# A change to a kernel

A Trainium2 kernel in Tile. Each change is traced through the code before it is run; then its result is given, and at the end why.

## The inputs

From the reference program:

~~~python
D_MODEL = 1024
BATCH = 1
SEQ = 512
DEPTH = 2
GRID_W = 64
CTX_LEN = 256
N_BRANCH = 4
BRANCH_W = D_MODEL // 2
CONV_W = 3
MLSTM_HEADS = 4
MLSTM_HD = BRANCH_W // MLSTM_HEADS
MLSTM_CHUNK = 64
POOL_WINDOWS = (2, 4, 8, 16)
POOL_GW = BRANCH_W // len(POOL_WINDOWS)
ATT_HEAD_DIM = 64
ATT_Q_HEADS = BRANCH_W // ATT_HEAD_DIM
ATT_KV_HEADS = 2
ATT_WINDOW = 128
ATT_BLOCK = 128
ROPE_BASE = 10000.0
SC_W = BRANCH_W
D_FF = 2816
EPS = 1e-6
SPLITS = (BRANCH_W, BRANCH_W, BRANCH_W, BRANCH_W, 4 * MLSTM_HEADS,
          BRANCH_W,
          ATT_Q_HEADS * ATT_HEAD_DIM, ATT_KV_HEADS * ATT_HEAD_DIM, ATT_KV_HEADS * ATT_HEAD_DIM,
          SC_W, SC_W, SC_W,
          N_BRANCH * D_MODEL)
IN_WIDTH = sum(SPLITS)
kernel_name = 'hybrid_mlstm_pool_swa_conv_diffusion_block'
_drawn_inputs = setup_inputs
def setup_inputs(seed: int = 0) -> dict:
    key = jax.random.key(seed)
    ks = jax.random.split(key, 20)
    D = D_MODEL
    nrm = lambda k, shape, s: jax.random.normal(k, shape, jnp.float32) * s
    x = nrm(ks[0], (BATCH, SEQ, D), 1.0)
    c = nrm(ks[1], (BATCH, D), 1.0)
    ctx = nrm(ks[2], (BATCH, CTX_LEN, D), 1.0)
    c_ctx = nrm(ks[3], (D,), 1.0)
    w_mod = nrm(ks[4], (DEPTH, D, 6 * D), 0.5 * D ** -0.5)
    b_mod = nrm(ks[5], (DEPTH, 6 * D), 0.01)
    norm_g = 1.0 + nrm(ks[6], (DEPTH, 4, D), 0.05)
    w_in = nrm(ks[7], (DEPTH, D, IN_WIDTH), D ** -0.5)
    mlstm_qk_conv = nrm(ks[8], (DEPTH, CONV_W, 2 * BRANCH_W), CONV_W ** -0.5)
    in_bias = nrm(ks[9], (DEPTH, 2, MLSTM_HEADS), 0.1)
    f_bias = jnp.linspace(3.0, 6.0, MLSTM_HEADS)[None, None] + nrm(ks[10], (DEPTH, 2, MLSTM_HEADS), 0.1)
    mlstm_gate_bias = jnp.concatenate([in_bias, f_bias], axis=1)
    pool_w = nrm(ks[11], (DEPTH, len(POOL_WINDOWS), POOL_GW, POOL_GW), POOL_GW ** -0.5)
    pool_scale = 1.0 + nrm(ks[12], (DEPTH, BRANCH_W), 0.05)
    attn_sink = nrm(ks[13], (DEPTH, ATT_Q_HEADS), 0.5)
    sconv_w = nrm(ks[14], (DEPTH, CONV_W, SC_W), CONV_W ** -0.5)
    w_branch = nrm(ks[15], (DEPTH, N_BRANCH, BRANCH_W, D), BRANCH_W ** -0.5)
    w_out = nrm(ks[16], (DEPTH, D, D), D ** -0.5)
    ffn_up = nrm(ks[17], (DEPTH, D, 2 * D_FF), D ** -0.5)
    ffn_conv = nrm(ks[18], (DEPTH, CONV_W, 2 * D_FF), CONV_W ** -0.5)
    ffn_down = nrm(ks[19], (DEPTH, D_FF, D), D_FF ** -0.5)
    return {'x': x, 'c': c, 'ctx': ctx, 'c_ctx': c_ctx, 'w_mod': w_mod, 'b_mod': b_mod, 'norm_g': norm_g,
            'w_in': w_in, 'mlstm_qk_conv': mlstm_qk_conv, 'mlstm_gate_bias': mlstm_gate_bias,
            'pool_w': pool_w, 'pool_scale': pool_scale, 'attn_sink': attn_sink, 'sconv_w': sconv_w,
            'w_branch': w_branch, 'w_out': w_out, 'ffn_up': ffn_up, 'ffn_conv': ffn_conv, 'ffn_down': ffn_down}
def setup_inputs(seed=0):
    import zlib
    import numpy as np
    out = dict(_drawn_inputs(seed))
    spreads = {}
    factors = {}
    for name, (base, spread) in spreads.items():
        noise = np.random.default_rng([zlib.crc32(name.encode()), seed]).standard_normal(out[name].shape)
        drawn = base * np.exp(spread * noise) if base else spread * noise
        out[name] = jnp.asarray(drawn.astype(out[name].dtype))
    for name, factor in factors.items():
        out[name] = (out[name] * factor).astype(out[name].dtype)
    return out
~~~

## The kernel

This version passes the check below. Parts that the changes do not touch are left out, as marked.

~~~python
import math
from itertools import cycle
from contextlib import ExitStack
import concourse.bass as bass
import concourse.tile as tile
from concourse import mybir
from concourse.bass import ds, ts
from concourse._compat import with_exitstack
F32 = mybir.dt.float32
F32R = mybir.dt.float32r
AF = mybir.ActivationFunctionType
ALU = mybir.AluOpType
AX = mybir.AxisListType
PSUM = bass.MemoryType.PSUM
P = 128
ARENA = 121 * 256
RATE_GATES = (1, 1.2)
RATE_MOD = 0.25
FIRST_GATES = (9, 18)
GATE_STOPS = (8, 16)
KV_CUT = (512, 256)
EDGES = ((0, 3, 6, 9, 12, 15, 17, 22), (0, 4, 8, 12, 15, 18, 22))
DOWN_ROWS = (5, 4)
DOWN_AHEAD = (2, 1)
D = 1024
KC = 8
TX = 512
TC = 256
T = 768
NT = 6
HM = 4
DFF = 2816
NF = DFF // P
EPS = 1e-6
O_Q, O_K, O_V, O_O, O_G, O_P = 0, 512, 1024, 1536, 2048, 2064
O_AQ, O_AK, O_AV = 2576, 3088, 3216
O_S9, O_S10, O_S11, O_BG = 3344, 3856, 4368, 4880
@with_exitstack
def block_kernel(
    ctx: ExitStack,
    tc: tile.TileContext,
    x,
    c,
    ctx_in,
    c_ctx,
    w_mod,
    b_mod,
    norm_g,
    w_in,
    qk_conv,
    gate_bias,
    pool_w,
    pool_scale,
    attn_sink,
# ... lines 55 to 66 left out
):
    nc = tc.nc
    PE, ACT, DVE, POOL = nc.tensor, nc.scalar, nc.vector, nc.gpsimd
    uid = [0]
    def nm(s):
        uid[0] += 1
        return f"{s}_{uid[0]}"
    def pool(name, side):
        return tc.alloc_tile_pool(name=nm(name), bufs=1, side=side)
    def t(p, shape, tag, dt=F32, bufs=1):
        return p.tile(shape, dt, tag=tag, name=nm(tag), bufs=bufs)
    class Arena:
        def __init__(self, base, words):
            self.base = base
            self.free = [[0, words, 0]]
            self.clock = 0
        def take(self, n, top=False):
            n = (n + 7) // 8 * 8
            if top:
# ... lines 86 to 90 left out
                return off, n
            best = None
            runs, i = [], 0
            while i < len(self.free):
                k = i
                while k + 1 < len(self.free) and self.free[k][0] + self.free[k][1] == self.free[k + 1][0]:
                    k += 1
                runs.append((i, k, sum(f[1] for f in self.free[i : k + 1])))
                i = k + 1
            for i0, k0, run in runs:
                for i in range(i0, k0 + 1):
                    size, age = 0, 0
                    for k in range(i, k0 + 1):
                        size += self.free[k][1]
                        age = max(age, self.free[k][2])
                        if size >= n:
                            inside = self.free[i][0] > self.free[i0][0]
                            key = (inside, run > n, run, age)
                            if best is None or key < best[0]:
                                best = (key, i, k)
                            break
            if best is None:
                raise MemoryError(f"arena: {n} of {sum(f[1] for f in self.free)} words")
            _, i, k = best
            off = self.free[i][0]
            end = off + n
            rest = [[max(f[0], end), f[0] + f[1] - max(f[0], end), f[2]] for f in self.free[i : k + 1]]
            self.free[i : k + 1] = [f for f in rest if f[1] > 0]
            return off, n
        def give(self, off, n):
            self.clock += 1
            self.free.append([off, n, self.clock])
            self.free.sort()
    class Pool:
        def __init__(self, top=False):
            self.tags = {}
            self.top = top
        def tile(self, shape, dt, tag, name=None, bufs=1):
            n = math.prod(shape[1:])
            slots = self.tags.setdefault(tag, [])
            if len(slots) < bufs:
                s = arena.take(n, self.top)
            else:
                s = slots.pop(0)
                assert s[1] >= n, tag
            slots.append(s)
            return at(name, shape, dt, arena.base + 4 * s[0])
        def place(self, tag):
            return arena.base + 4 * self.tags[tag][-1][0]
        def release(self, *tags):
            for tg in tags or list(self.tags):
                for s in self.tags.pop(tg):
                    arena.give(*s)
    RAW, WH = 5, 3
    words = 2 * KC * T + (RAW + WH) * 1024 + ARENA
    nc.alloc_sbuf_tensor("slab", [P, words], F32)
    base = nc.sbuf_base - 4 * words
    perm = pool("perm", "left")
    def at(name, shape, dt, off):
        return nc.alloc_sbuf_tensor_at(nm(name), shape, dt, offset=off).ap()
    UH = at("UH", [P, KC, T], F32R, base)
    UL = at("UL", [P, KC, T], F32R, base + 4 * KC * T)
    ring = base + 8 * KC * T
    arena = Arena(ring + 4096 * (RAW + WH), ARENA)
    slots = {
        "raw": [ring + 4096 * i for i in range(RAW)],
        "wh": [ring + 4096 * (RAW + i) for i in range(WH)],
    }
    def slot(kind):
        s = slots[kind].pop(0)
        slots[kind].append(s)
        return s
    def more_slots(raw):
        for _ in range(raw):
            slots["raw"].append(arena.base + 4 * arena.take(1024)[0])
    ps_ = {"mm": 2, "b2": 1, "b1": 2, "pool": tc.alloc_tile_pool(name="psum", bufs=1, space=PSUM)}
    def pst(tag, w):
        return ps_["pool"].tile([P, w], F32, tag=tag, name=nm(tag), bufs=ps_[tag])
    def mm():
        return pst("mm", 1024)
    def b2():
        return pst("b2", 1024)
    def b1():
        return pst("b1", 512)
    def small(tag, n, bufs):
        return perm.tile([P, n], F32, tag=tag, name=nm(tag), bufs=bufs)
    crow = t(perm, [16, P], "crow")
    nc.sync.dma_start(crow[0:8, :], c.rearrange("o (k q) -> (o k) q", q=P))
    nc.scalar.dma_start(crow[8:16, :], c_ctx.rearrange("(k q) -> k q", q=P))
    ident = t(perm, [P, P], "ident")
    nc.scalar.dma_start(ident, k_ident)
    mhalf = t(perm, [P, 1], "mhalf")
    POOL.memset(mhalf, -0.5)
    sel = t(perm, [P, 2, 2], "sel")
    POOL.memset(sel, 0.0)
    POOL.memset(sel[:, 0, 0:1], 1.0)
    POOL.memset(sel[:, 1, 1:2], 1.0)
    selr = t(perm, [P, 2, 2], "selr", F32R)
    ACT.copy(selr, sel)
    lnc = t(perm, [P, 1], "lnc")
    POOL.memset(lnc, -0.5 * math.log(P) - 2.0 * math.log(2.0))
    one = t(perm, [P, 1], "one")
    POOL.memset(one, 1.0)
    warm = t(perm, [P, 1], "warm")
    ACT.activation(warm, one, AF.Tanh)
# ... lines 196 to 201 left out
    DVE.scalar_tensor_tensor(cth, cth, 1.0, cc, op0=ALU.add, op1=ALU.mult)
    sc = t(perm, [P, KC, 2], "sc")
    DVE.tensor_scalar(sc.rearrange("p k v -> p v k"), cth, 0.5, None, op0=ALU.mult)
    gates_d = [tc.dram_tile([32, P, T if i == 0 else TX], F32, name=f"gates{i}") for i in range(2)]
    gdram = tc.dram_tile([2, 2, 2, D], F32, name="gdram")
    x1d = tc.dram_tile([T, D], F32, name="x1d")
    x2d = tc.dram_tile([T, D], F32, name="x2d")
    rows_d = [tc.dram_tile([8, 1544], F32, name=f"rows{i}") for i in range(2)]
    low = [POOL]
    def split(raw):
        raw, off = raw
        h = at("wh", [P, 1024], F32R, slot("wh"))
        lo = at("wl", [P, 1024], F32R, off)
        ACT.copy(h, raw)
        low[0].tensor_sub(lo, raw, h.bitcast(F32))
        return h, lo
    def load(src, k):
        off = slot("raw")
        raw = at("raw", [P, 1024], F32, off)
        nc.sync.dma_start(raw.rearrange("p (k c) -> p k c", k=k), src)
        return raw, off
    ahead = {}
    def wcols(l, w, col):
        if (l, col) in ahead and w.tensor.name == w_in.tensor.name:
            return ahead.pop((l, col))
        return split(load(w[:, col : col + P].rearrange("(k p) c -> p k c", p=P), KC))
    def umap(part, q):
        a, b = {0: (0, TX), 1: (TX, T), None: (0, T)}[part]
        return [(UL if q else UH)[:, k, a:b] for k in range(KC)]
    def spans(hx, hc, cut=TX):
        return ([(0, c0, c0 + cut) for c0 in range(0, TX, cut)] if hx else []) + ([(1, TX, T)] if hc else [])
    def even(hc):
        return [(None, 0, T // 2), (None, T // 2, T)] if hc else [(0, 0, TX)]
    def wide(ps, hc):
        return ps[:, TX - T // 2 : TX + T // 2] if hc else ps
# ... lines 237 to 250 left out
    def proj(*args):
        for _ in proj_steps(*args):
            pass
    def fm_steps(wts, ps, sps, stops=(), parts=1):
        u = [{sp[0]: umap(sp[0], q) for sp in sps} for q in range(2)]
        return proj_steps(ps, *wts, u[0], u[1], KC, lambda i: i * P, sps, stops, parts)
    def fm(l, w, col, hc, place=mm):
        wts = wcols(l, w, col)
        ps = wide(place(), hc)
        for _ in fm_steps(wts, ps, even(hc)):
            pass
        return ps
    def fms(l, w, cols, cut, on, mid):
# ... lines 264 to 267 left out
        for i, sp in enumerate(sps):
# ... lines 269 to 271 left out
            for wt, ps, (col, hc) in zip(wts, pss, cols):
                if sp[0] == 1 and not hc:
                    continue
                for _ in fm_steps(wt, ps, [sp], range(0, 24, 4), 2 if l == 0 and col < 4880 else 1):
                    if n >= on:
                        next(mid, None)
                n += 1
        return pss
    def params(l, q):
        prow = perm.tile([P, P], F32, tag="prow", name=nm("prow"), bufs=1)
# ... lines 282 to 288 left out
        pc = perm.tile([P, 120], F32, tag="pcol", name=nm("pcol"), bufs=2)
        DVE.tensor_copy(pc, ps[:, 0:120])
        sk = perm.tile([P, 8], F32, tag="sink", name=nm("sink"), bufs=2)
        q.dma_start(sk, attn_sink[l].partition_broadcast(P))
        return pc, sk
    def conv_params(l):
        fc = perm.tile([P, 132], F32, tag="fcol", name=nm("fcol"), bufs=2)
        fr = ffn_conv[l].rearrange("n (k q) -> (n k) q", q=P)
        for i in range(2):
            fro = perm.tile([66, P], F32, tag="prow", name=nm("frow"), bufs=1)
            nc.sync.dma_start(fro, fr[66 * i : 66 * (i + 1), :])
            ps = b1()
            PE.transpose(ps[:, 0:66], fro, ident[0:66, 0:66])
            DVE.tensor_copy(fc[:, 66 * i : 66 * (i + 1)], ps[:, 0:66])
        return fc
    pcs = {}
    halves = (slice(0, D // 2), slice(D // 2, D))
    mods = [perm.tile([P, 6, KC, 2], F32, tag="mod", name=nm("mod"), bufs=2) for _ in range(2)]
    def mod_finish(l, ch, row, md, ks=slice(0, KC)):
        pc = pcs[l][0]
        ps = b1()
        for k in range(KC)[ks]:
# ... lines 311 to 314 left out
            )
        mc = mods[l][:, ch, ks]
        shape = [P, len(range(KC)[ks]), 2]
        DVE.tensor_tensor(
            mc,
            ps[:, 0:16].rearrange("p (k v) -> p k v", v=2)[:, ks],
            pc[:, ch * 8 : ch * 8 + 8][:, ks].unsqueeze(2).to_broadcast(shape),
            op=ALU.add,
        )
        if ch in (1, 4):
            g = pc[:, 48 + (0 if ch == 1 else 16) :][:, 0:8][:, ks]
            DVE.scalar_tensor_tensor(mc, mc, 1.0, g.unsqueeze(2).to_broadcast(shape), op0=ALU.add, op1=ALU.mult)
        elif ch in (2, 5):
            g = pc[:, 48 + (8 if ch == 2 else 24) :][:, 0:8]
            gc = md.tile([P, 2, KC], F32, tag="gc", name=nm("gc"), bufs=1)
            DVE.tensor_tensor(
# ... lines 331 to 334 left out
            gr = md.tile([16, P], F32, tag="gr", name=nm("gr"), bufs=1)
            DVE.tensor_copy(gr, ps2[0:16, 0:P])
            nc.sync.dma_start(gdram[l, ch // 3].rearrange("v (k q) -> (v k) q", q=P), gr)
    def mod_dve(l, ch, md):
        vs = (0, 1) if (l == 0 or ch < 2) else (0,)
        row = []
        for hf in range(2):
            acc = {v: md.tile([P, 512], F32, tag=f"macc{v}", name=nm("macc"), bufs=1) for v in vs}
            for k2 in range(4):
                mr = md.tile([P, 2, 512], F32, tag="mraw", name=nm("mraw"), bufs=2)
                nc.sync.dma_start(
                    mr,
                    w_mod[l, k2 * 256 : (k2 + 1) * 256, ch * D + hf * 512 : ch * D + (hf + 1) * 512].rearrange(
                        "(k p) c -> p k c", p=P
                    ),
                )
                for kk in range(2):
                    k = 2 * k2 + kk
                    for v in vs:
                        if k == 0:
                            DVE.tensor_scalar(acc[v], mr[:, kk], sc[:, k, v : v + 1], None, op0=ALU.mult)
                        else:
                            DVE.scalar_tensor_tensor(
                                acc[v], mr[:, kk], sc[:, k, v : v + 1], acc[v], op0=ALU.mult, op1=ALU.add
                            )
                if k2 == 1:
                    yield
            ps = b1()
            hi = at("mh", [P, 2, 512], F32R, md.place("mraw"))
            for i, v in enumerate(vs):
                lo = at("ml", [P, 512], F32R, md.place(f"macc{v}"))
                ACT.copy(hi[:, v], acc[v])
                low[0].tensor_sub(lo, acc[v], hi[:, v].bitcast(F32))
                for m in (hi[:, v], lo):
                    PE.matmul(
                        ps[0:2, :],
                        lhsT=selr[:, v, :],
                        rhs=m,
                        start=i == 0 and m is not lo,
                        stop=i == len(vs) - 1 and m is lo,
                    )
            r = md.tile([2, 512], F32, tag="mrow", name=nm("mrow"), bufs=2)
            ACT.copy(r, ps[0:2, :])
            row.append(r)
            yield
        mod_finish(l, ch, row, md)
    def mod_load(tag, ch, hf, k2, md):
        mr = md.tile([P, 2, 512], F32, tag=tag, name=nm(tag), bufs=4)
        nc.sync.dma_start(
            mr,
            w_mod[0, k2 * 256 : (k2 + 1) * 256, ch * D + hf * 512 : ch * D + (hf + 1) * 512].rearrange(
                "(k p) c -> p k c", p=P
            ),
        )
        return mr
    def mod_row(ch, hf, ps, md):
        r = md.tile([2, 512], F32, tag=f"row{ch}", name=nm("mrow"), bufs=2)
        ACT.copy(r, ps[0:2, :])
        mod_finish(0, ch, {hf: r}, md, slice(4 * hf, 4 * hf + 4))
    def mod_first(ch, hf, md):
        acc = [md.tile([P, 512], F32, tag=f"macc{v}", name=nm("macc"), bufs=1) for v in range(2)]
        for k2 in range(4):
            mr = mod_load("mraw", ch, hf, k2, md)
            for kk in range(2):
                k = 2 * k2 + kk
                for v in range(2):
                    if k == 0:
                        DVE.tensor_scalar(acc[v], mr[:, kk], sc[:, k, v : v + 1], None, op0=ALU.mult)
                    else:
                        DVE.scalar_tensor_tensor(
# ... lines 405 to 408 left out
        for v in range(2):
            PE.matmul(ps[0:2, :], lhsT=sel[:, v, :], rhs=acc[v], start=v == 0, stop=v == 1)
        mod_row(ch, hf, ps, md)
        yield
    def mod_pe(ch, hf, md):
        ps = b1()
        for k2 in range(4):
            mr = mod_load("praw", ch, hf, k2, md)
            for kk in range(2):
                k = 2 * k2 + kk
                PE.matmul(ps[0:2, :], lhsT=sc[:, k, :], rhs=mr[:, kk], start=k == 0, stop=k == KC - 1)
            yield
        mod_row(ch, hf, ps, md)
    def square(np_, ss, src):
        sq = np_.tile([P, D // 2], F32, tag="sq", name=nm("sq"), bufs=2)
        ACT.activation(sq, src, AF.Square, scale=D**-0.5, accum_out=ss)
    def rstd(s0, s1):
        ms = small("ms", 1, 6)
        POOL.tensor_scalar(ms, s0, s1, EPS, op0=ALU.add, op1=ALU.add)
        r = small("rs", 1, 6)
        POOL.tensor_tensor(r, ms, mhalf, op=ALU.pow)
        return r
    def to_u(np_, l, which, j0, xns, ks=range(KC)):
# ... lines 432 to 435 left out
        for k in ks:
# ... lines 437 to 439 left out
            tt = np_.tile([P, n], F32, tag="tt", name=nm("tt"), bufs=3)
# ... lines 441 to 446 left out
    def gains(np_, l, which, hc):
        gs = []
        for part in range(2 if hc else 1):
            g = np_.tile([P, D], F32, tag=f"gt{part}", name=nm("gt"), bufs=1)
            nc.sync.dma_start(g, gdram[l, which, part].partition_broadcast(P))
            gs.append(g)
        return gs
    def residual(np_, gs, j, y, src, v, dst, last):
        xr = np_.tile([P, D], F32, tag="xr", name=nm("xr"), bufs=2)
# ... lines 456 to 460 left out
        r = rstd(s0[:, 0:1], s0[:, 1:2])
        s1 = None if last else small("ss", 2, 8)
        for i, h in enumerate(halves):
            DVE.scalar_tensor_tensor(xr[:, h], v[:, h], r, xr[:, h], op0=ALU.mult, op1=ALU.add)
            if not last:
                square(np_, s1[:, i : i + 1], xr[:, h])
        nc.sync.dma_start(dst, xr)
        if not last:
            r = rstd(s1[:, 0:1], s1[:, 1:2])
            ACT.activation(v[:, halves[0]], xr[:, halves[0]], AF.Copy, scale=r)
            DVE.tensor_scalar(v[:, halves[1]], xr[:, halves[1]], r, None, op0=ALU.mult)
    def dwconv(dst, src, w, hc):
        n = T if hc else TX
        ACT.activation(dst[:, 0:n], src[:, 0:n], AF.Copy, scale=w[1])
        for a, b in ((0, TX),) + (((TX, T),) if hc else ()):
            DVE.scalar_tensor_tensor(
                dst[:, a + 1 : b], src[:, a : b - 1], w[0], dst[:, a + 1 : b], op0=ALU.mult, op1=ALU.add
            )
            DVE.scalar_tensor_tensor(
                dst[:, a : b - 1], src[:, a + 1 : b], w[2], dst[:, a : b - 1], op0=ALU.mult, op1=ALU.add
            )
    def gate_prep(l, gp, cols):
# ... lines 483 to 485 left out
        gl = t(gp, [P, KC, 100], "gl", F32R)
        POOL.memset(gh.bitcast(F32), 0.0)
        POOL.memset(gl.bitcast(F32), 0.0)
        brow = t(gp, [1, 100], "brow")
        POOL.memset(brow, 0.0)
        ones = t(gp, [1, 256], "ones")
        POOL.memset(ones, 1.0)
        for i, q in enumerate((0, 2, 1, 3)):
            s = graw[:, :, 4 * q : 4 * q + 4]
# ... lines 495 to 509 left out
        R = 36
        def row(tag, n=T):
            return gp.tile([R, n], F32, tag=tag, name=nm(tag), bufs=1)
        ig, lf = row("ig"), row("lf")
        for dst, p0 in ((ig, 0), (lf, 64)):
            POOL.memset(dst, 0.0)
            DVE.tensor_copy(dst[0:4, 0:TC], ps[32 * (p0 > 0) : 32 * (p0 > 0) + 4, TX:T])
            DVE.tensor_copy(dst[0:4, TC:T], ps[32 * (p0 > 0) : 32 * (p0 > 0) + 4, 0:TX])
# ... lines 518 to 522 left out
        DVE.scalar_tensor_tensor(lf, lf, 0.0, t1, op0=ALU.min, op1=ALU.subtract)
        m = row("m")
        DVE.tensor_tensor_scan(m, lf, ig, 0.0, op0=ALU.add, op1=ALU.max)
        keep = row("t1")
        POOL.memset(keep, 1.0)
        POOL.memset(keep[:, 0:T:P], 0.0)
        b = row("b")
        DVE.tensor_tensor_scan(b, keep, lf, 0.0, op0=ALU.mult, op1=ALU.add)
# ... lines 531 to 534 left out
        mp = row("mp", NT)
        POOL.memset(mp[:, 0:1], 0.0)
        DVE.tensor_copy(mp[:, 1:NT], m[:, P - 1 : T - 1 : P])
        stg = row("stg", 1544)
        dcy = row("dcy", 8)
        POOL.memset(dcy, 0.0)
        DVE.tensor_tensor(dcy[:, 0:NT], rr[:, P - 1 : T : P], mp, op=ALU.add)
        ACT.activation(stg[:, 1536:1544], dcy, AF.Exp)
        def natural(dst, src, fn):
            fn(dst[0:4, TX:T], src[0:4, 0:TC], lnc[0:4])
            fn(dst[0:4, 0:TX], src[0:4, TC:T], lnc[0:4])
            fn(dst[32:36, 0:T][:, ::-1], src[32:36, 0:T], lnc[32:36])
        POOL.memset(stg[:, 0:1536], 0.0)
        natural(stg[:, 0:T], rr, lambda o, i, b: DVE.tensor_copy(o, i))
        v3 = lambda a: a.rearrange("p (c t) -> p c t", t=P)
        t2 = row("ig")
        DVE.tensor_tensor(v3(t2), v3(rr), mp.unsqueeze(2).to_broadcast([R, NT, P]), op=ALU.add)
# ... lines 552 to 555 left out
        for i in range(3):
            n_ = row(f"nat{i}")
            POOL.memset(n_, 0.0)
            nat.append(n_)
        natural(nat[0], cs, lambda o, i, b: DVE.tensor_scalar(o, i, b, None, op0=ALU.add))
        t3 = row("lf")
        DVE.tensor_tensor(
# ... lines 563 to 575 left out
    def att_prep(l, ap):
        rope = t(ap, [P, 2, TX], "rope")
        mask = t(ap, [P, 768], "mask")
        nc.scalar.dma_start(rope, k_rope)
        (nc.sync if l == 0 else nc.scalar).dma_start(mask, k_mask)
        kh = [t(ap, [P, T], f"kh{g}", F32R) for g in range(2)]
        kl = [t(ap, [P, T], f"kl{g}", F32R) for g in range(2)]
        vv = t(ap, [P, NT, 2, P], "vv", F32R)
        return rope, mask, kh, kl, vv
    def attention(l, ap, pools, kept, ys, pc, sk, mid):
        hc = l == 0
        rope, mask, kh, kl, vv = kept
        def roped(ps, hcx):
            n = T if hcx else TX
            q = ap.tile([P, T], F32, tag="qraw", name=nm("qraw"), bufs=2)
            ACT.copy(q[:, 0:n], ps[:, 0:n])
            pr = b1()
            PE.matmul(pr, lhsT=rotm, rhs=q[:, 0:TX], start=True, stop=True)
            tmp = ap.tile([P, TX], F32, tag="rtmp", name=nm("rtmp"), bufs=1)
            DVE.tensor_mul(tmp, pr, rope[:, 1])
            DVE.tensor_mul(q[:, 0:TX], q[:, 0:TX], rope[:, 0])
            DVE.tensor_add(q[:, 0:TX], q[:, 0:TX], tmp)
            return q
        psk, psv, *psq = fms(l, w_in[l], ((O_AK, True), (O_AV, True), (O_AQ, hc)), KV_CUT[l], 0, mid)
# ... lines 600 to 607 left out
        v = ap.tile([P, T], F32, tag="qraw", name=nm("qraw"), bufs=2)
# ... lines 609 to 616 left out
        yield
        bp = pools[0]
        av_part = iter(())
        for jq in range(4):
            q = roped(psq.pop() if psq else fm(l, w_in[l], O_AQ + jq * P, hc), hc)
            n = T if hc else TX
            X = bp.tile([P, 2, T], F32R, tag="X", name=nm("X"), bufs=2)
# ... lines 624 to 630 left out
            for i in range(6 if hc else 4):
                pt = bp.tile([P, 2, 648], F32, tag="pt", name=nm("pt"), bufs=2)
# ... lines 633 to 643 left out
                for hd in range(2):
# ... lines 645 to 669 left out
                    if hd:
                        DVE.reciprocal(den, den)
                        for q in range(2):
                            DVE.tensor_scalar(pt[:, q, 0:w], pt[:, q, 0:w], den[:, q : q + 1], None, op0=ALU.mult)
                    if next(av_part, 0) is None:
                        yield
                def finish(i=i, jq=jq, g=g, kts=kts, pt=pt):
                    av = b1()
                    last = None
                    def times(k0, kk, ph, pl):
                        for r in (ph, pl):
                            for a, kt in enumerate(kk):
                                PE.matmul(
                                    av[:, 0:256],
                                    lhsT=vv[:, kt, g, :],
                                    rhs=r[:, a * 256 : a * 256 + 256],
                                    start=k0 + a == 0 and r is ph,
                                    stop=k0 + a == len(kts) - 1 and r is pl,
                                )
                    for k0 in range(0, len(kts), 2):
# ... lines 690 to 699 left out
                        ph = bp.tile([P, 512], F32R, tag="ph", name=nm("ph"), bufs=2)
                        pl = bp.tile([P, 512], F32R, tag="pl", name=nm("pl"), bufs=2)
                        ACT.copy(ph[:, 0:nn], tp[:, 0:nn])
                        DVE.tensor_sub(pl[:, 0:nn], tp[:, 0:nn], ph[:, 0:nn].bitcast(F32))
                        if last:
                            times(*last)
                        last = (k0, kk, ph, pl)
                        yield
                    times(*last)
                    lo = bp.tile([64, 256], F32, tag="avl", name=nm("avl"), bufs=1)
                    ACT.copy(lo, av[64:128, 0:256])
                    yr = bp.tile([P, P], F32, tag="yr", name=nm("yr"), bufs=2)
# ... lines 712 to 722 left out
    def mlstm_head(l, h, cols, pc, ml, ct, hml):
# ... lines 724 to 726 left out
        def conv_silu(col, f, tag, c):
            w = T if c else TX
            ps = fm(l, w_in[l], col, c)
            cv = ct.tile([P, T], F32, tag="ct", name=nm("cv"), bufs=2)
            dwconv(cv, ps, [pc[:, 80 + 8 * i + f :][:, 0:1] for i in range(3)], c)
            th = ct.tile([P, T], F32, tag="ct", name=nm("th"), bufs=2)
            ACT.activation(th[:, 0:w], cv[:, 0:w], AF.Tanh, scale=0.5)
            o = ml.tile([P, T], F32, tag=tag, name=nm(tag), bufs=1)
            DVE.scalar_tensor_tensor(o[:, 0:w], th[:, 0:w], 1.0, cv[:, 0:w], op0=ALU.add, op1=ALU.mult)
            return o
        def colap(q, j, d):
            return cols[:, j // 3, (j % 3) * 108 + q * 36 + 32 * d + h :][:, 0:1]
        k2 = conv_silu(O_K + h * P, 4 + h, "k2", True)
        ps = fm(l, w_in[l], O_V + h * P, True)
        vs = ct.tile([P, T], F32, tag="ct", name=nm("vs"), bufs=2)
        ACT.copy(vs, ps[:, 0:T])
        v1 = ml.tile([P, NT, 130], F32, tag="v1", name=nm("v1"), bufs=1)
        POOL.memset(v1[:, :, 128:129], 1.0)
        for a in range(2):
            pv = b1()
# ... lines 747 to 749 left out
        kw = [ml.tile([P, NT, P], F32, tag=f"kw{d}", name=nm("kw"), bufs=1) for d in range(2)]
        for a in range(2):
# ... lines 752 to 754 left out
            for j in range(3):
                jj = 3 * a + j
                ACT.activation(kw[0][:, jj], pk[:, j * P : (j + 1) * P], AF.Copy, scale=colap(1, jj, 0))
                DVE.tensor_scalar(kw[1][:, jj], pk[:, j * P : (j + 1) * P], colap(1, jj, 1), None, op0=ALU.mult)
        yield
        q2 = conv_silu(O_Q + h * P, h, "q2", hc)
        E = []
        ibs = []
        for d in range(2):
            rb = ml.tile([P, T], F32, tag="rb", name=nm("rb"), bufs=1)
            nc.sync.dma_start(rb, rows_d[l][4 * d + h, 0:T].partition_broadcast(P))
            e = ml.tile([P, NT, P], F32, tag=f"E{d}", name=nm("E"), bufs=1)
            for j in range(njs):
                ACT.activation(e[:, j], rb[:, j * P : (j + 1) * P], AF.Exp, bias=colap(0, j, d))
            sg = 1 if d == 0 else -1
            POOL.affine_select(
                e[:, 0:njs],
                e[:, 0:njs],
# ... lines 773 to 777 left out
            )
            E.append(e)
        yield
        for a in range(2):
# ... lines 782 to 796 left out
        hs = ml.tile([P, NT, P], F32, tag="hs", name=nm("hs"), bufs=1)
        for d in range(2):
            order = [4, 5, 0, 1, 2, 3] if d == 0 else [5, 4, 3, 2, 1, 0]
            ib = ml.tile([P, 776], F32, tag="ib", name=nm("ib"), bufs=1)
            nc.sync.dma_start(ib, rows_d[l][4 * d + h, T : T + 776].partition_broadcast(P))
            C = [None]
            for a in range(2):
# ... lines 804 to 807 left out
                for i, j in enumerate(js):
                    ci = 3 * a + i
                    cn = ml.tile([P, 129], F32, tag="C", name=nm("C"), bufs=6)
                    if ci == 0:
                        DVE.tensor_copy(cn, pu[:, 0:129])
                    else:
# ... lines 814 to 820 left out
                        )
                    C.append(cn)
            qs = ml.tile([P, T], F32, tag="qs", name=nm("qs"), bufs=1)
            POOL.tensor_mul(qs[:, 0:n], q2[:, 0:n], ib[:, 0:n])
            yield
            A = b2()
# ... lines 827 to 833 left out
            for a in range(2):
# ... lines 835 to 849 left out
                else:
                    hb = ml.tile([P, 3, P], F32, tag="rb", name=nm("hb"), bufs=1)
# ... lines 852 to 855 left out
        th = ct.tile([P, T], F32, tag="ct", name=nm("th3"), bufs=2)
# ... lines 857 to 862 left out
    def new_ys(yp, hc):
        w = T if hc else TX
        both = [[yp.tile([P, w], F32R, tag=f"y{q}", name=nm("ys"), bufs=4) for _ in range(4)] for q in range(2)]
        views = lambda a, b: [[y[:, a:b] for y in ys] for ys in both]
        return {0: views(0, TX), 1: views(TX, T) if hc else None, None: both}
    def put_ys(ys, f, src, hc):
        for part, (a, b) in enumerate(((0, TX), (TX, T))):
            if part == 1 and not hc:
                continue
            h, lo = ys[part][0][f], ys[part][1][f]
            ACT.copy(h, src[:, a:b])
            DVE.tensor_sub(lo, src[:, a:b], h.bitcast(F32))
    def gate_tile(l, nb, f, p, stops=()):
        n = T if l == 0 else TX
        wts = wcols(l, w_in[l], O_BG + nb * D + f * P)
        pg = wide(mm(), l == 0)
        yield from fm_steps(wts, pg, even(l == 0), stops)
        th = p.tile([P, T], F32, tag="th", name=nm("bth"), bufs=2 if l == 0 else 4)
        ACT.activation(th[:, 0:n], pg[:, 0:n], AF.Tanh, scale=0.5)
        yield th
    def early_gates(l, nbs, p):
        n = T if l == 0 else TX
        for nb in nbs:
            for f in range(8):
                for th in gate_tile(l, nb, f, p, GATE_STOPS):
                    if th is None:
                        yield
                nc.sync.dma_start(gates_d[l][nb * 8 + f, :, 0:n], th[:, 0:n])
                yield
    def merge(l, nb, ys, acc, ct, first, kept, last=False):
        hc = l == 0
        places = cycle((mm, mm, b2) if last else (mm,))
        n = T if hc else TX
        yh, yl = ({p: y and y[q] for p, y in ys.items()} for q in range(2))
        for f in range(8):
            if kept:
                th = ct.tile([P, T], F32, tag="th", name=nm("bth"), bufs=2 if hc else 4)
# ... lines 900 to 903 left out
            if ff == 0:
                bw = split(
                    load(w_branch[l, nb, :, f * P : (f + 2) * P].rearrange("(k p) c -> p k c", p=P), 4)
                )
            pb = wide(next(places)(), hc)
            proj(pb, bw[0], bw[1], yh, yl, 4, lambda i: i * 256 + ff * P, even(hc))
            pb = pb[:, 0:n]
            if first:
                DVE.scalar_tensor_tensor(acc[f][:, 0:n], th[:, 0:n], 1.0, pb, op0=ALU.add, op1=ALU.mult)
            else:
                DVE.scalar_tensor_tensor(pb, th[:, 0:n], 1.0, pb, op0=ALU.add, op1=ALU.mult)
                DVE.tensor_add(pb if last else acc[f][:, 0:n], acc[f][:, 0:n], pb)
            if last:
                ACT.activation(UH[:, f, 0:n], pb, AF.Copy, scale=0.5)
                DVE.scalar_tensor_tensor(
# ... lines 919 to 921 left out
    def sconv_branch(l, ys, pc, ct):
        hc = l == 0
        n = T if hc else TX
        for f in range(4):
            pss = []
            for o in (O_S10, O_S11, O_S9):
                ps = fm(l, w_in[l], o + f * P, hc)
                if o == O_S10:
                    z = ct.tile([P, T], F32, tag="pd", name=nm("z"))
                    ACT.copy(z[:, 0:n], ps[:, 0:n])
                elif o == O_S11:
                    DVE.tensor_mul(z[:, 0:n], ps[:, 0:n], z[:, 0:n])
                    cv = ct.tile([P, T], F32, tag="sa", name=nm("zc"))
# ... lines 935 to 939 left out
    def pool_branch(l, ys, pc, ct):
        hc = l == 0
        n = T if hc else TX
        WD = 816
        for g in range(4):
            ps = fm(l, w_in[l], O_P + g * P, hc)
            pd = ct.tile([P, WD], F32, tag="pd", name=nm("pd"))
            POOL.memset(pd[:, 0:16], 0.0)
            POOL.memset(pd[:, 528:544], 0.0)
            ACT.copy(pd[:, 16:528], ps[:, 0:TX])
            if hc:
                POOL.memset(pd[:, 800:816], 0.0)
                ACT.copy(pd[:, 544:800], ps[:, TX:T])
            wd = WD if hc else 544
            s = ct.tile([P, WD], F32, tag="sa", name=nm("s"))
            DVE.tensor_add(s[:, 1:wd], pd[:, 0 : wd - 1], pd[:, 1:wd])
            a, b = 1, wd
            for q in range(g):
                d = 1 << q
                s2 = ct.tile([P, WD], F32, tag=("sb", "sa")[q % 2], name=nm("s"))
                DVE.tensor_add(s2[:, a + d : b - d], s[:, a : b - 2 * d], s[:, a + 2 * d : b])
                s, a, b = s2, a + d, b - d
            iv = ct.tile([P, T], F32, tag="th", name=nm("iv"), bufs=2 if hc else 4)
# ... lines 963 to 966 left out
            def ending(g=g, iv=iv):
                pw = ct.tile([P, P], F32, tag="pw", name=nm("pw"), bufs=1)
                nc.sync.dma_start(pw, pool_w[l, g])
                yb = ct.tile([P, T], F32, tag=("sb", "sa")[g % 2], name=nm("yb"))
                for i, w in ((0, TX), (TX, TC)) if hc else ((0, TX),):
                    py = b1()
                    PE.matmul(py[:, 0:w], lhsT=pw, rhs=iv[:, i : i + w], start=True, stop=True)
                    ACT.activation(yb[:, i : i + w], py[:, 0:w], AF.Copy, scale=pc[:, 116 + g : 117 + g])
                put_ys(ys, g, yb, hc)
            if g:
                last()
            last = ending
            yield
        last()
        yield
    def run(*gens):
        live = [[g, r, 0.0] for g, r in gens]
        while live:
            for g in list(live):
                g[2] += g[1]
                while g[2] >= 1:
                    g[2] -= 1
                    try:
                        next(g[0])
                    except StopIteration:
                        live.remove(g)
                        break
    def seq(*gens):
        for g in gens:
            yield from g
    def xsrc(l, j):
        if l == 0:
            return x[0, j * P : (j + 1) * P, :] if j < 4 else ctx_in[0, (j - 4) * P : (j - 3) * P, :]
        return x2d[j * P : (j + 1) * P, :]
    n0 = Pool()
    xts = []
    def load_x(j):
        xt = n0.tile([P, D], F32, tag="x0" if j < 4 else "x1", name=nm("x0"), bufs=4)
        xts.append(xt)
        if j < 4:
            nc.sync.dma_start(xt, xsrc(0, j))
    def first(j):
        xt = xts[j]
        sq = n0.tile([P, D], F32, tag="sq", name=nm("sq"), bufs=1)
        ss = small("ss", 2, 8)
        ACT.activation(sq, xt, AF.Square, scale=D**-0.5, accum_out=ss[:, 0:1])
        r = rstd(ss[:, 0:1], 0.0)
        if j < 2:
            ACT.activation(xt, xt, AF.Copy, scale=r)
        else:
            DVE.tensor_scalar(xt, xt, r, None, op0=ALU.mult)
    def firsts():
        for j in range(4):
            yield
            load_x(j)
            first(j)
        for col in (O_AK, O_AV, O_AQ):
            ahead[0, col] = wcols(0, w_in[0], col)
        for j in (4, 5):
            load_x(j)
    pcs[0] = params(0, nc.scalar)
    for hf in range(2):
        run((mod_first(1, hf, n0), 1), (mod_pe(0, hf, n0), 1), (firsts() if hf == 0 else iter(()), 1))
        list(to_u(n0, 0, 0, 0, xts[0:4], range(4 * hf, 4 * hf + 4)))
    n0.release(*[tg for tg in n0.tags if tg not in ("x1", "sq", "tt")])
    def late():
        for j in (4, 5):
            nc.sync.dma_start(xts[j], xsrc(0, j))
            yield
        for j in (4, 5):
            first(j)
            yield
        yield from to_u(n0, 0, 0, 4, xts[4:6])
        n0.release()
    late = late()
    rotm = t(perm, [P, P], "rotm")
    nc.sync.dma_start(rotm, k_rot)
    for l in range(2):
        low[0] = POOL
        if l == 1:
            more_slots(raw=2)
        hc = l == 0
        njs = NT if hc else 4
        n = T if hc else TX
        pc, sk = pcs[l]
        yp = Pool(l == 0)
        cols = t(yp, [P, 2, 324], "cols")
        ys = new_ys(yp, hc)
        ap = Pool()
        kept = att_prep(l, ap)
        gp = Pool()
        prep = gate_prep(l, gp, cols)
        pools = []
        att = attention(l, ap, pools, kept, ys, pc, sk, late)
        gates = early_gates(l, (2, 0, 3), ap)
        for g in (att, prep) + (gates,) * FIRST_GATES[l]:
            next(g)
        list(prep)
        gp.release()
        bp = Pool()
        pools.append(bp)
        side = [(gates, RATE_GATES[l])]
        if l == 0:
            side.append((seq(*[mod_dve(0, ch, bp) for ch in (2, 4, 3, 5)]), RATE_MOD))
        run((att, 1), *side)
        bp.release()
        ap.release()
        low[0] = DVE
        mg = Pool()
        acc = [t(mg, [P, n], f"acc{f}") for f in range(8)]
        for tg in ("pd", "sa", "sb"):
            t(mg, [P, 816], tg)
        hml = [t(mg, [P, n], f"hml{f}") for f in range(4)]
        ml = Pool()
        def fills():
            yield from merge(l, 2, ys, acc, mg, True, True)
            y2 = new_ys(yp, hc)
            yield from sconv_branch(l, y2, pc, mg)
            yield from merge(l, 3, y2, acc, mg, False, True)
            y3 = new_ys(yp, hc)
            yield from pool_branch(l, y3, pc, mg)
            yield from merge(l, 1, y3, acc, mg, False, False)
        mp = Pool()
        y4 = {}
        def heads():
            for h in range(4):
                yield from mlstm_head(l, h, cols, pc, ml, mg, hml)
            ml.release()
            y4.update(new_ys(mp, hc))
            for f in range(4):
                put_ys(y4, f, hml[f], hc)
                yield
        run((heads(), 1), (fills(), 1))
        yp.release()
        mg.release("ct", "pd", "sa", "sb", "pw", *[f"hml{f}" for f in range(4)])
        wr = Pool()
        def rows(wr, w, k, bufs):
            raw, _ = load(w[k * P : (k + 1) * P, :].unsqueeze(1), 1)
            h = wr.tile([P, 1024], F32R, tag="wrh", name=nm("wrh"), bufs=bufs)
            lo = wr.tile([P, 1024], F32R, tag="wrl", name=nm("wrl"), bufs=bufs)
            ACT.copy(h, raw)
            low[0].tensor_sub(lo, raw, h.bitcast(F32))
            return h, lo
        fc = conv_params(l)
        ws = []
        if not hc:
            UH, UL = (at("U1", [P, KC, TX], F32R, base + 4 * KC * TX * i) for i in range(2))
            arena.give(-(RAW + WH) * 1024 - 2 * KC * TC, 2 * KC * TC)
        for k, _ in enumerate(merge(l, 0, y4, acc, mg, False, True, True)):
            if k < 6:
                ws.append(rows(wr, w_out[l], k, KC))
        mg.release("th")
        mp.release()
        ws += [rows(wr, w_out[l], k, KC) for k in range(len(ws), KC)]
        mg.release()
        yb = Pool()
        y = [t(yb, [P, D], f"y{j}") for j in range(njs)]
        np_ = Pool()
        gs = gains(np_, l, 0, hc)
        late = iter(())
        for j in range(njs):
            ps = mm() if j % 3 < 2 else b2()
            for k in range(KC):
                for pi, (m_, q) in enumerate(((UH, 0), (UH, 1), (UL, 0))):
                    for h in halves:
                        PE.matmul(
                            ps[:, h],
                            lhsT=m_[:, k, j * P : (j + 1) * P],
                            rhs=ws[k][q][:, h],
# ... lines 1136 to 1138 left out
            if j % 2 == 0:
                list(late)
            residual(np_, gs, j, ps, xsrc(l, j), y[j], x1d[j * P : (j + 1) * P, :], False)
            if j % 2:
                late = to_u(np_, l, 1, j - 1, y[j - 1 : j + 1])
        wr.release()
        wr = Pool()
        fp = Pool()
        if l == 1:
            more_slots(raw=4)
        ring = cycle((mm, mm, b2))
        pss = []
        def up_pair(f):
# ... lines 1152 to 1157 left out
            for q in range(2):
                ps = pss.pop(0) if pss else fm(l, ffn_up[l], cols[q], hc, lambda: next(ring)())
                cvt = fp.tile([P, T], F32, tag="cv", name=nm("fcv"), bufs=3)
                dwconv(cvt, ps, [fc[:, 44 * i + 22 * q + f :][:, 0:1] for i in range(3)], hc)
                cv.append(cvt)
            ACT.activation(cv[0][:, 0:n], cv[0][:, 0:n], AF.Silu)
            DVE.tensor_mul(cv[1][:, 0:n], cv[0][:, 0:n], cv[1][:, 0:n])
            ah = wr.tile([P, n], F32R, tag="ah", name=nm("ah"), bufs=5)
            al = wr.tile([P, n], F32R, tag="al", name=nm("al"), bufs=5)
# ... lines 1167 to 1169 left out
        def down(av, ws, j, ps, i0, i1, hs=(halves,)):
            for hh in hs:
                for i in range(i0, i1):
                    for pi, (q, r) in enumerate(((0, 0), (0, 1), (1, 0))):
                        for h in hh:
                            PE.matmul(
                                ps[:, h],
                                lhsT=av[i][q][:, j * P : (j + 1) * P],
                                rhs=ws[i][r][:, h],
                                start=pi == 0 and i == 0,
                                stop=pi == 2 and i == len(av) - 1,
                            )
        def ffn():
            edges = EDGES[l]
            pairs = [up_pair(0)]
            for g in range(len(edges) - 1):
                lo, hi = edges[g], edges[g + 1]
                while len(pairs) < hi:
                    pairs.append(up_pair(len(pairs)))
                    yield
                ws = [rows(wr, ffn_down[l], f, DOWN_ROWS[l]) for f in range(lo, hi)]
                if hi < NF:
                    pairs.append(up_pair(hi))
                    yield
                if hi == NF:
                    break
                for j in range(njs):
                    ps = next(ring)()
                    down(pairs[lo:hi], ws, j, ps, 0, hi - lo)
                    if g == 0:
                        ACT.copy(y[j], ps)
                    else:
                        DVE.tensor_add(y[j], ps, y[j])
                yield
            ffn.last = (pairs[lo:hi], ws)
        if l == 0:
            pcs[1] = params(1, nc.sync)
            up = ffn()
            for _ in range(2):
                next(up)
            run((up, 1), (seq(*[mod_dve(1, ch, fp) for ch in (1, 0, 2, 4, 3, 5)]), 1))
        else:
            run((ffn(), 1))
        fp.release()
        np_ = Pool()
        av, ws = ffn.last
        gs = gains(np_, l, 1, hc)
        late = iter(())
        pss = []
        for j in range(DOWN_AHEAD[l]):
            pss.append(next(ring)())
            down(av, ws, j, pss[j], 0, len(av) - 1)
        for j in range(njs):
            end = j == njs - 1
            if j < DOWN_AHEAD[l]:
                down(av, ws, j, pss[j], len(av) - 1, len(av))
            else:
                pss.append(next(ring)())
                down(av, ws, j, pss[j], 0, len(av), [halves[0:1], halves[1:2]] if end else [halves])
            if j % 2 == 0:
                list(late)
            for h in halves if end else [slice(0, D)]:
                DVE.tensor_add(y[j][:, h], pss[j][:, h], y[j][:, h])
            dst = x2d[j * P : (j + 1) * P, :] if l == 0 else out[0, j * P : (j + 1) * P, :]
            residual(np_, gs, j, y[j], x1d[j * P : (j + 1) * P, :], y[j], dst, l == 1)
            if l == 0 and j % 2:
                late = to_u(np_, 1, 0, j - 1, y[j - 1 : j + 1])
        if l == 0:
            def ending(np_, yb, late):
                yield from late
                np_.release()
                yb.release()
            late = ending(np_, yb, late)
            wr.release()
            np_.release("gt0", "gt1", "xr", "sq")
            yb.release(*[f"y{j}" for j in range(4)])
            continue
# ... lines 1247 to 1251 left out
_INS = [
# ... lines 1253 to 1272 left out
_OUTS = [((1, 512, 1024), "float32")]
def _constants():
# ... lines 1275 to 1289 left out
    mask = np.zeros((P, 768), f)
    i, j = np.arange(P)[:, None], np.arange(P)[None, :]
    mask[:, 256:384] = np.where(j >= i, 0.0, -1e30)
    mask[:, 512:640] = np.where(j <= i, 0.0, -1e30)
# ... lines 1294 to 1300 left out
def kernel(**inputs):
# ... lines 1302 to 1307 left out
    arrays, args = {}, []
    src = [(f"in_{n}_dram", inputs[n]) for n in _INS] + list(_constants().items())
    for name, a in src:
        a = _np.ascontiguousarray(a)
        arrays[name] = a
        args.append(nc.dram_tensor(name, a.shape, _mybir.dt.from_np(a.dtype), kind="ExternalInput").ap())
    for i, (shape, dtype) in enumerate(_OUTS):
        dt = _mybir.dt.from_np(_np.dtype(dtype))
        args.append(nc.dram_tensor(f"out_{i}_dram", shape, dt, kind="ExternalOutput").ap())
    with _tile.TileContext(nc) as tc:
# ... lines 1318 to 1322 left out
~~~

## The check

Each version is built for the chip and then run in the instruction-level simulator with its race detector on. The run must end, and the outputs must be finite and agree with the reference within bounds. A version can fail by a data race, a semaphore race, a deadlock, NaN or inf, wrong values, a read of memory that it has not written, or a refusal by the build. The simulator fills memory that was never written with NaN and refuses most reads of bytes that still belong to an earlier tile. Tile gives a tile its slot at its first write; tiles of one tag take their slots in the order in which the code first writes them, while other ready work may be reordered; a deadlock over slots is found when the kernel is built.

## Change 1, to the kernel above

~~~diff
--- before.py
+++ after.py
@@ -15,7 +15,8 @@
 P = 128
 ARENA = 121 * 256
 RATE_GATES = (1, 1.2)
-RATE_MOD = 0.25
+RATE_MOD = 0.1
+RATE_MID = 0.2
 FIRST_GATES = (9, 18)
 GATE_STOPS = (8, 16)
 KV_CUT = (512, 256)
@@ -141,6 +142,19 @@
             for tg in tags or list(self.tags):
                 for s in self.tags.pop(tg):
                     arena.give(*s)
+    class Scratch:
+        def __init__(self, **places):
+            self.places = places
+            self.last = {}
+        def tile(self, shape, dt, tag, name=None, bufs=1):
+            if tag in self.places:
+                self.last[tag] = self.places[tag].pop(0)
+                self.places[tag].append(self.last[tag])
+            else:
+                self.last[tag] = slot("raw")
+            return at(name, shape, dt, self.last[tag])
+        def place(self, tag):
+            return self.last[tag]
     RAW, WH = 5, 3
     words = 2 * KC * T + (RAW + WH) * 1024 + ARENA
     nc.alloc_sbuf_tensor("slab", [P, words], F32)
@@ -1042,7 +1056,7 @@
     rotm = t(perm, [P, P], "rotm")
     nc.sync.dma_start(rotm, k_rot)
     for l in range(2):
-        low[0] = POOL
+        low[0] = DVE
         if l == 1:
             more_slots(raw=2)
         hc = l == 0
@@ -1067,11 +1081,10 @@
         pools.append(bp)
         side = [(gates, RATE_GATES[l])]
         if l == 0:
-            side.append((seq(*[mod_dve(0, ch, bp) for ch in (2, 4, 3, 5)]), RATE_MOD))
+            side.append((mod_dve(0, 2, bp), RATE_MOD))
         run((att, 1), *side)
         bp.release()
         ap.release()
-        low[0] = DVE
         mg = Pool()
         acc = [t(mg, [P, n], f"acc{f}") for f in range(8)]
         for tg in ("pd", "sa", "sb"):
@@ -1096,7 +1109,13 @@
             for f in range(4):
                 put_ys(y4, f, hml[f], hc)
                 yield
-        run((heads(), 1), (fills(), 1))
+        side = []
+        if l == 0:
+            tmp = Scratch(
+                macc0=[mg.place("hml2")], macc1=[mg.place("hml3")], mrow=[mg.place("hml1"), mg.place("sb")]
+            )
+            side.append((seq(*[mod_dve(0, ch, tmp) for ch in (4, 3)]), RATE_MID))
+        run((heads(), 1), (fills(), 1), *side)
         yp.release()
         mg.release("ct", "pd", "sa", "sb", "pw", *[f"hml{f}" for f in range(4)])
         wr = Pool()
@@ -1207,7 +1226,7 @@
             up = ffn()
             for _ in range(2):
                 next(up)
-            run((up, 1), (seq(*[mod_dve(1, ch, fp) for ch in (1, 0, 2, 4, 3, 5)]), 1))
+            run((up, 1), (seq(mod_dve(0, 5, fp), *[mod_dve(1, ch, fp) for ch in (1, 0, 2, 4, 3, 5)]), 1.3))
         else:
             run((ffn(), 1))
         fp.release()
~~~

### Trace

1. The diff, hunk by hunk.
 - Constants: `RATE_MOD` goes from 0.25 to 0.1, and `RATE_MID = 0.2` is new.
 - `Scratch`: a pool-like class. Named tags rotate over given byte addresses; other tags take `slot("raw")`.
 - `low[0] = DVE` from the top of each layer; the later `low[0] = DVE` goes.
 - Attention phase: `mod_dve` now runs only channel 2 in `bp`.
 - Heads and fills phase, l = 0: channels 4 and 3 run as a third generator. `macc0` is at `hml2`, `macc1` at `hml3`, `mrow` alternates between `hml1` and `sb`, `mraw` is in the raw ring.
 - FFN, l = 0: `mod_dve(0, 5, fp)` goes in front of the layer-1 channels, at rate 1.3.

2. `low[0]` change. `low[0].tensor_sub(lo, raw, h.bitcast(F32))` now runs on DVE during attention. Both inputs are SBUF tiles over the same 128 partitions, so they start in the same quadrant. The Trainium skill's page on VectorE ties its hang model to two SBUF inputs in different quadrants, which does not arise here. In `mod_dve` the same subtraction uses `acc[v]` and `hi[:, v]`, both starting at partition 0. This is legal.

3. Does each modulation channel still exist before its use? `mod_first(1, …)` and `mod_pe(0, …)` make channels 1 and 0. Channel 2 ends before the attention `run` returns, because `while live` drains every generator. Its gate goes through `gdram` to `gains(np_, l, 0, hc)`, which comes later. Channels 4 and 3 end before the second `run` returns, ahead of `to_u(np_, l, 1, …)`. Channel 5 ends inside the FFN `run`, ahead of `gains(np_, l, 1, hc)`. Every channel is issued before its reader.

4. Does `Scratch` serve every tag that `mod_dve` asks for? The tags are `macc0`, `macc1`, `mraw` and `mrow`. `gc` and `gr` arise only under `elif ch in (2, 5)`, not for 4 and 3. `mraw` is [128, 2, 512], 4096 bytes per partition, exactly a raw slot. `place("mraw")` returns the most recent one, and no yield lies between the last `mraw` and `hi`, so no `load` intervenes. `macc` takes 2048 bytes inside an `hml` of 768 × 4 = 3072. Sizes and addresses close.

5. FFN placement. `fp` already gave `macc0`, `macc1`, `mraw`, `mrow` for channels 1 and 0, and `gc`, `gr` for channel 2. Channel 5 adds no new tag size there, so space does not grow.

6. Lifetimes of the borrowed places, the real question. `hml[f]` receives the output of head f and is read after all heads:

 `for f in range(4): put_ys(y4, f, hml[f], hc)`

 `Scratch` names these bytes again, so program order decides what they hold. The generator must be done with `hml1` before head 1 writes it, and with `hml2` before head 2 does. Ordering between aliased accesses cannot help: if the issue order interleaves the two uses, the later write overwrites the earlier value.

7. `mod_dve` by hand. Each half yields once at `k2 == 1` and once after `row.append(r)`: four yields per channel, eight for two, so a ninth `next` finishes. At 0.2 per round a `next` falls in rounds 5, 10, …, 45 (five additions of 0.2 reach 1.0).
 - Round 5: channel 4, half 0, k 0 to 3 accumulate in `hml2` and `hml3`.
 - Round 10: the rest of half 0; row 0 is written to `hml1`.
 - Round 15: half 1 starts, accumulating in `hml2` and `hml3`.
 - Round 20: half 1 ends; row 1 goes to `sb`.
 - Round 25: `mod_finish` for channel 4 takes both rows; channel 3 half 0 starts.
 - Round 30: row 0 of channel 3 goes to `hml1`. Round 35: half 1 starts. Round 40: row 1 goes to `sb`. Round 45: `mod_finish` for channel 3.

8. When do the heads write? Let N be the yields of one `mlstm_head`. `heads` comes first in each round, so head h issues its last segment in round N(h+1)+1. Visible yields are one after `kw`, one after `E`, and one per direction after `qs`: N is at least 4. More may lie in the unseen lines of the loops. The line that writes `hml[h]` is left out; the argument `hml` and its place in `put_ys` show that head h fills it, and `hs` is complete only after the direction loop, so the write belongs in the tail.
 - N = 4: head 1 ends in round 9, head 2 in round 13, head 3 in round 17. The row goes into `hml1` in round 10 and the accumulators into `hml2` in round 15, while `put_ys` reads from round 17 on. Head outputs are destroyed.
 - N = 8: head 1 ends in round 17, between the row write of round 10 and its read in round 25, so channel 4's scale row is replaced. Head 2 ends in round 25 and head 3 in round 33; `macc0` is then rewritten in rounds 25, 30, 35 and 40, over `hml2`. The reads come in rounds 33 to 36.
 - N = 12: head 1 ends in round 25, and row 0 of channel 3 overwrites `hml1` in round 30, before the read at about round 49. Head 2 ends in round 37; `macc0` is written in round 40.
 Safety for `hml1` needs 2N + 1 above 45, so N of at least 23.

9. Can N be 23? `heads` and `fills` share rate 1. In `fills`, `merge` runs eight times for each of three branches, `sconv_branch` has four trips, and `pool_branch` has five visible yields. With one yield per trip that is about 33 rounds. A head of 23 yields would make 92 rounds. The exact counts lie in lines left out, so N stays an estimate, but the visible structure of a head (loops of `a` and two directions) points far below 23.

10. `sb`: the `pool_branch` steps write `sb` for g of 1 and above. Row 1 lives over rounds 20 to 25 and 40 to 45, and pooling at about rounds 21 to 25 would overwrite channel 4's row as well. That is a second way to wrong modulation, dependent on the same hidden counts.

11. Kind of failure. The overwritten data are finite: partial modulation sums, rows or head outputs. Does anything become unordered? Both users lie in the same slab and the kernel already shares arena bytes under new names at the same addresses, so accesses are ordered in issue order and the result is a stable wrong value. Do unwritten bytes get read? `put_ys` reads tiles fully written by the heads, then partly overwritten with written data. No.

12. Forecast. The other hunks close. The fault ranked first is the reuse of `hml1` to `hml3` across rounds 5 to 45, while the heads fill those tiles: for every N from 4 to 22 either a head's output or a modulation row is overwritten before its reader. Only an unseen N of 23 or more would save it. Expected result: finite values that disagree with the reference.

Verdict before the run: it gives wrong values (chance of passing: 17 in 100).

### Result

The version read memory that it had not written, or went out of bounds.

~~~text
RuntimeError: Attempt to read data for sbuf tensor hml2_1092_1093_3917 (id: 584) accessed memory that's potentially conflicting with
  - ml_1731_7000 (line 164, id: 926)
~~~

## Trying a fix

Step 8 found this fault: `hml2_1092_1093_3917` is a head's output, and `ml_1731_7000`, made through `at` on line 164, is the `lo` that `mod_dve` puts at `macc0`, hence on `hml2`. `RATE_MID = 0.2` sets it off; the borrower must finish before head 1 writes.

~~~diff
--- before.py
+++ after.py
@@ -17,5 +17,5 @@
 RATE_GATES = (1, 1.2)
 RATE_MOD = 0.1
-RATE_MID = 0.2
+RATE_MID = 1.5
 FIRST_GATES = (9, 18)
 GATE_STOPS = (8, 16)
~~~

At 1.5 the nine steps fall one in each odd round and two in each even round, ending in round 6. Four visible yields put head 1's tail at round 9 or later; `sb` is likely untouched until then. In `merge`, `bw` likely crosses odd-to-even boundaries: two `mraw` loads plus at most two head loads, which three `wh` slots already imply, fit five raw slots. Hidden yields and `b1` use remain risks. Chance of passing: 77 in 100.

The patched version passed the check.

The run confirms that issuing all of channels 4 and 3 by round 6 keeps them ahead of the stores of heads 1 to 3; that the four visible yields are the whole count, and the guessed margins of `bw` and `sb`, it does not show. The patch cures the fault and gives up the spread over later rounds. Only the rate holds the order: no printed line ties the generator's end to head 1, whose store and full count of yields lie in lines left out. The patched version was not run on a chip.

## Why change 1 failed

The check's rule decides: most reads of bytes that belong to another tile are refused, whatever they hold, and this one was. Before the change, channels 4 and 3 took their scratch from `bp`, released before `mg` took space for the `hml` tiles, so the two uses could not interleave.

By the message and the printed code, with the line that stores `hml[h]` left out, a chip would be harmed too: the first 512 columns of head 2's output are replaced by modulation data before use (not run).

The trace in hindsight. Step 8 reached the cause: "`macc0` is then rewritten in rounds 25, 30, 35 and 40, over `hml2`". Step 11 went wrong. Beside ordering it asked only "Do unwritten bytes get read?" and answered no because every byte had been written, so step 12 forecast wrong values. `at` makes a new tensor for each call, so the refusal meets `hml2` before any output is compared.

The same arithmetic tests the counts of step 8: with four yields per head, the last writer before the read in round 19 would be `macc` in round 15. If the checker reports that last writer, the `ml` in the message does not fit 4. With 8 or 12 the last writer would be `ml`. A count of 5 fits on this point too, but head 2 would then store in round 16, between the accumulator's writes in round 15 and its reads in round 20, and that read should be refused first. The count stays open.

Of the further hazards, rows still go to `hml1` and, as in step 10, to `sb` in the patched version. Modulation now ends in round 6, before head 1's tail, where its left-out store is taken to lie, and well before the pooling rounds that step 10 estimated, and that version passed the simulator.

To carry over. When a change lends a later-used tile's bytes to a generator run alongside its writer, check in issue order that the borrower's last access precedes the owner's first store, or that its first store follows the owner's last read. If neither holds, expect this checker to refuse most reads, by the owner or by the borrower, of bytes that the other wrote in between, even when every byte is finite.
